# A change to a kernel

A Trainium2 kernel in Tile. Each change is traced through the code before it is run; then its result is given, and at the end why.

## The inputs

From the reference program:

~~~python
D_MODEL = 1024
BATCH = 1
SEQ = 512
DEPTH = 2
N_MIXERS = 2
N_ATTN_LAYERS = (DEPTH + 1) // 2
N_MLSTM_LAYERS = DEPTH // 2
DIL_CONFIGS = ((128, 1), (512, 4), (2048, 16))
N_GROUPS = len(DIL_CONFIGS)
ATTN_HEADS = 8
ATTN_HEAD_DIM = 128
ATTN_WIDTH = ATTN_HEADS * ATTN_HEAD_DIM
ATTN_IN_WIDTH = N_GROUPS * 3 * ATTN_WIDTH
ROT_DIM = ATTN_HEAD_DIM // 4
ROPE_THETA = 500000.0
BLOCK = 128
MLSTM_HEADS = 8
MLSTM_QK_DIM = D_MODEL // 2 // MLSTM_HEADS
MLSTM_V_DIM = D_MODEL // MLSTM_HEADS
QK_WIDTH = MLSTM_HEADS * MLSTM_QK_DIM
MLSTM_IN_WIDTH = 2 * QK_WIDTH + 2 * D_MODEL + 2 * MLSTM_HEADS
MLSTM_CHUNK = 64
CONV_WIDTH = 4
D_FF = -(-8 * D_MODEL // (3 * 256)) * 256
RMS_EPS = 1e-6
kernel_name = 'hybrid_dilated_attn_mlstm'
_drawn_inputs = setup_inputs
def setup_inputs(seed: int = 0) -> dict:
    key = jax.random.key(seed)
    ks = jax.random.split(key, 20)
    def dense(k, shape, fan_in):
        return jax.random.normal(k, shape, jnp.float32) * (fan_in ** -0.5)
    def gain(k, shape):
        return 1.0 + 0.05 * jax.random.normal(k, shape, jnp.float32)
    x = jax.random.normal(ks[0], (BATCH, SEQ, D_MODEL), jnp.float32)
    offset = jax.random.randint(ks[1], (BATCH, 1), 0, 4096, dtype=jnp.int32)
    positions = offset + jnp.arange(SEQ, dtype=jnp.int32)[None, :]
    return {
        'x': x,
        'positions': positions,
        'attn_norm': gain(ks[2], (N_ATTN_LAYERS, D_MODEL)),
        'attn_w_in': dense(ks[3], (N_ATTN_LAYERS, D_MODEL, ATTN_IN_WIDTH), D_MODEL),
        'attn_w_out': dense(ks[4], (N_ATTN_LAYERS, ATTN_WIDTH, D_MODEL), ATTN_WIDTH),
        'mlstm_norm': gain(ks[5], (N_MLSTM_LAYERS, D_MODEL)),
        'mlstm_w_in': dense(ks[6], (N_MLSTM_LAYERS, D_MODEL, MLSTM_IN_WIDTH), D_MODEL),
        'mlstm_conv_w': dense(ks[7], (N_MLSTM_LAYERS, CONV_WIDTH, 2 * QK_WIDTH), CONV_WIDTH),
        'mlstm_conv_b': 0.02 * jax.random.normal(ks[8], (N_MLSTM_LAYERS, 2 * QK_WIDTH), jnp.float32),
        'mlstm_ig_bias': 0.1 * jax.random.normal(ks[9], (N_MLSTM_LAYERS, MLSTM_HEADS), jnp.float32),
        'mlstm_fg_bias': 3.0 + 0.1 * jax.random.normal(ks[10], (N_MLSTM_LAYERS, MLSTM_HEADS), jnp.float32),
        'mlstm_head_gain': gain(ks[11], (N_MLSTM_LAYERS, D_MODEL)),
        'mlstm_w_out': dense(ks[12], (N_MLSTM_LAYERS, D_MODEL, D_MODEL), D_MODEL),
        'ffn_norm': gain(ks[13], (DEPTH, D_MODEL)),
        'ffn_w_in': dense(ks[14], (DEPTH, D_MODEL, 2 * D_FF), D_MODEL),
        'ffn_w_out': dense(ks[15], (DEPTH, D_FF, D_MODEL), D_FF),
        'final_norm': gain(ks[16], (D_MODEL,)),
    }
def setup_inputs(seed=0):
    import zlib
    import numpy as np
    out = dict(_drawn_inputs(seed))
    spreads = {}
    factors = {'attn_norm': 2.711,
     'mlstm_conv_b': 4.767,
     'mlstm_ig_bias': 200.0,
     'mlstm_fg_bias': 32.08,
     'mlstm_head_gain': 5.13}
    for name, (base, spread) in spreads.items():
        noise = np.random.default_rng([zlib.crc32(name.encode()), seed]).standard_normal(out[name].shape)
        drawn = base * np.exp(spread * noise) if base else spread * noise
        out[name] = jnp.asarray(drawn.astype(out[name].dtype))
    for name, factor in factors.items():
        out[name] = (out[name] * factor).astype(out[name].dtype)
    return out
~~~

## The kernel

This version passes the check below. Parts that the changes do not touch are left out, as marked.

~~~python
import itertools
import math
from contextlib import ExitStack
import numpy as np
import concourse.bass as bass
import concourse.tile as tile
from concourse import mybir
from concourse._compat import with_exitstack
F32 = mybir.dt.float32
F32R = mybir.dt.float32r
I32 = mybir.dt.int32
AF = mybir.ActivationFunctionType
ALU = mybir.AluOpType
AX = mybir.AxisListType
P = 128
SEQ = 512
D = 1024
KC = D // P
TB = SEQ // P
HEADS = 8
D_FF = 2816
FC = D_FF // P
EPS = 1e-6
NEG = -1e30
QK_SCALE = 128.0 ** -0.5
TWO_PI = 2.0 * math.pi
ROUND = 1.5 * 2.0 ** 23
# ... lines 28 to 30 left out
PT_BUFS = 4
W_BUFS = 3
SPLITS = [(0, 0), (0, 1), (1, 0)]
K_ID, K_MA, K_M2, K_GA, K_GB, K_MC, K_MB, K_INV, K_SGN, K_END = (
    0, 128, 384, 512, 640, 768, 772, 776, 777, 778)
def shape_constants():
# ... lines 37 to 49 left out
    c[:, K_INV] = np.tile(inv, 8)
    c[:, K_SGN] = np.where(np.arange(P) % 32 < 16, -1.0, 1.0)
    return c
@with_exitstack
def tile_hybrid_dilated_attn_mlstm(
# ... lines 55 to 57 left out
):
# ... lines 59 to 61 left out
    def pool(stack, name, **kw):
        return stack.enter_context(tc.tile_pool(name=name, bufs=1, **kw))
# ... lines 64 to 66 left out
    ps = pool(ctx, "psum", space=bass.MemoryType.PSUM)
    def tap(name, ap):
        if dbg is not None and name in dbg:
            nc.sync.dma_start(dbg[name], ap.bitcast(F32) if ap.dtype == F32R else ap)
    cst = cp.tile([P, K_END], F32, name="cst")
# ... lines 72 to 77 left out
    attn_rows = cp.tile([KC, P], F32, name="attn_rows")
    nc.scalar.dma_start(attn_rows, attn_norm.rearrange("a (r p) -> (a r) p", p=P))
    ones = cp.tile([P, P], F32, name="ones")
    nc.vector.memset(ones, 1.0)
    warm = cp.tile([P, 1], F32, name="warm")
    nc.scalar.activation(warm, ones[:, 0:1], AF.Sin)
    cols = cp.tile([P, 80], F32, name="cols")
    rows = cp.tile([80 - KC, P], F32, name="rows")
    row_of = {"attn": 0}
    def load_rows():
        r0 = KC
        nc.gpsimd.dma_start(cst[:, P:], consts[:, P:])
        for key, src in (
            ("mlstm", mlstm_norm[0:1]), ("ffn", ffn_norm), ("head", mlstm_head_gain[0:1]),
            ("convb", mlstm_conv_b[0:1]), ("convw", mlstm_conv_w[0]),
        ):
            flat = src.rearrange("a (r p) -> (a r) p", p=P)
            n = flat.shape[0]
            row_of[key] = r0
            nc.gpsimd.dma_start(rows[r0 - KC:r0 - KC + n, :], flat)
            r0 += n
    def transpose_rows():
        tp = ps.tile([P, 512], F32, tag="t", name="rowsT", bufs=1)
        nc.tensor.transpose(tp[:, :80 - KC], rows, ident[:80 - KC, :80 - KC])
        nc.vector.tensor_copy(cols[:, KC:], tp[:, :80 - KC])
    def col(key, i):
        return cols[:, row_of[key] + i:row_of[key] + i + 1]
    later = []
    tick = [0]
    order = itertools.count()
    def defer(n, fn):
        later.append((tick[0] + n, next(order), fn))
    def advance():
        tick[0] += 1
        run_deferred(lambda t: t <= tick[0])
    def run_deferred(due=lambda t: True):
        while True:
            ready = sorted((e for e in later if due(e[0])), key=lambda e: e[:2])
            if not ready:
                return
            later.remove(ready[0])
            ready[0][2]()
    def acc_tile(name):
        return ps.tile([P, 512], F32, tag="acc", name=name, bufs=3)
    def rsqrt_newton(tp_pool, v, n, name, y=None):
        if y is None:
            y = tp_pool.tile([P, n], F32, tag="rs_y%d" % n, name=name + "_y", bufs=2)
        a = tp_pool.tile([P, n], F32, tag="rs_a%d" % n, name=name + "_a", bufs=2)
        nc.vector.tensor_single_scalar(a.bitcast(I32), v.bitcast(I32), 1, op=ALU.arith_shift_right)
        nc.vector.tensor_scalar(y.bitcast(I32), a.bitcast(I32), -1, 0x5F3759DF, op0=ALU.mult, op1=ALU.add)
        for _ in range(3):
            nc.vector.scalar_tensor_tensor(a, y, -0.5, y, op0=ALU.mult, op1=ALU.mult)
            nc.vector.tensor_tensor(a, a, v, op=ALU.mult)
            nc.vector.scalar_tensor_tensor(y, a, 1.5, y, op0=ALU.add, op1=ALU.mult)
        return y
    def load_chunk(src, shape, name):
        n = int(np.prod(shape[1:]))
        view = lambda t: t[:, :n].rearrange("p (a b) -> p a b", a=shape[1])
        raw = wp.tile([P, 1024], F32, tag="wraw", name=name + "_w", bufs=W_BUFS)
        if isinstance(src, list):
            w = n // shape[1] // len(src)
            for i, s in enumerate(src):
                nc.sync.dma_start(view(raw)[:, :, i * w:(i + 1) * w], s)
        else:
            nc.sync.dma_start(view(raw), src)
        return raw, n, view, name
    def split_chunk(chunk):
        raw, n, view, name = chunk
        hi = wp.tile([P, 1024], F32R, tag="whi", name=name + "_h", bufs=W_BUFS)
        lo = wp.tile([P, 1024], F32R, tag="wlo", name=name + "_l", bufs=W_BUFS)
        nc.scalar.activation(hi[:, :n], raw[:, :n], AF.Copy)
        nc.vector.tensor_tensor(lo[:, :n], raw[:, :n], hi[:, :n].bitcast(F32), op=ALU.subtract)
        return view(hi), view(lo)
    def split_weights(src, shape, name):
        return split_chunk(load_chunk(src, shape, name))
    def weight_chunk(w2d, ch, c0, n, name):
        rows = slice(ch * 4 * P, (ch * 4 + n) * P)
        if isinstance(w2d, list):
            src = [w[rows, c:c + P].rearrange("(k p) n -> p k n", p=P) for w, c in w2d]
        else:
            src = w2d[rows, c0:c0 + 256].rearrange("(k p) n -> p k n", p=P)
        return load_chunk(src, [P, n, 256], name)
    def split_act(hi, lo, src, gain):
        if gain is None:
            nc.scalar.activation(hi, src, AF.Copy)
            nc.vector.tensor_tensor(lo, src, hi.bitcast(F32), op=ALU.subtract)
        else:
            nc.scalar.activation(hi, src, AF.Copy, scale=gain)
            nc.vector.scalar_tensor_tensor(lo, src, gain, hi.bitcast(F32), op0=ALU.mult, op1=ALU.subtract)
    def x_tiles(name):
        hi = [xp.tile([P, SEQ], F32R, tag="xh%d" % k, name="%s_h%d" % (name, k)) for k in range(KC)]
        lo = [xp.tile([P, SEQ], F32R, tag="xl%d" % k, name="%s_l%d" % (name, k)) for k in range(KC)]
        return hi, lo
    def project(pairs, w2d, c0, nk, evac, name, hook=None, ready=()):
        hi, lo = pairs
        acc = [acc_tile("%s_%d" % (name, m)) for m in range(2)]
        for ch in range((nk + 3) // 4):
            n = min(4, nk - 4 * ch)
            whl = ready[ch] if ready else split_chunk(weight_chunk(w2d, ch, c0, n, "%s_k%d" % (name, ch)))
            for m in range(2):
                for k in range(n):
                    kk = 4 * ch + k
                    for a, b in SPLITS:
                        nc.tensor.matmul(
                            acc[m], whl[a][:, k, m * P:(m + 1) * P], (hi, lo)[b][kk],
                            start=(kk == 0 and (a, b) == SPLITS[0]),
                            stop=(kk == nk - 1 and (a, b) == SPLITS[-1]))
                if 4 * ch + n == nk:
                    if hook is not None and m == 0:
                        hook()
                    evac(m, acc[m])
            advance()
    def project_tokens(pairs, w2d, c0, evac, name, tok=lambda t, tb: t[:, tb * P:(tb + 1) * P]):
        acc = [acc_tile("%s_%d" % (name, m)) for m in range(2)]
        for ch in range(KC // 4):
            whl = split_chunk(weight_chunk(w2d, ch, c0, 4, "%s_k%d" % (name, ch)))
            for m in range(2):
                for i in range(2):
                    for k in range(4):
                        kk = ch * 4 + k
                        for a, b in SPLITS:
                            nc.tensor.matmul(
                                acc[m][:, i * 256:(i + 1) * 256],
                                tok(pairs[a][kk], 2 * m + i), whl[b][:, k, :],
                                start=(kk == 0 and i == 0 and (a, b) == SPLITS[0]),
                                stop=(kk == KC - 1 and (a, b) == SPLITS[-1]),
                                skip_group_check=True)
                if ch == KC // 4 - 1:
                    evac(m, acc[m])
            advance()
    def transpose_into(dst_ps, i, src, n=P):
        nc.tensor.transpose(dst_ps[:, i * n:(i + 1) * n], src, ident)
    def inverse_rms(v, name, box=None):
        r = npl.tile([P, TB], F32, tag="rtok", name=name + "r", bufs=2)
        rbc = npl.tile([P, SEQ], F32, tag="rbc", name=name + "rbc")
        parts = {}
        def finish():
            nc.vector.tensor_scalar(v, v, 1.0 / D, EPS, op0=ALU.mult, op1=ALU.add)
            rsqrt_newton(npl, v, TB, name + "r", r)
            dg = parts["dg"] = npl.tile([P, SEQ], F32, tag="ssum", name=name + "dg")
            for tb in range(TB):
                nc.vector.tensor_scalar(dg[:, tb * P:(tb + 1) * P], ident, r[:, tb:tb + 1], None, op0=ALU.mult)
        def hook():
            bp = ps.tile([P, 512], F32, tag="t", name=name + "bc", bufs=1)
            nc.tensor.matmul(bp, ones, parts["dg"], start=True, stop=True)
            nc.vector.tensor_copy(rbc, bp)
        if box is None:
            finish()
        else:
            box["finish"] = finish
        return rbc, r, hook
    w_in = attn_w_in[0]
    hp = pool(ctx, "h")
    npl = pool(ctx, "norm")
    h = [hp.tile([P, SEQ], F32, name="h%d" % k) for k in range(KC)]
    with ExitStack() as actx:
        ap = pool(actx, "attn")
        first_w = []
        def tok_tile(name):
            return ap.tile([P, 2, SEQ], F32, tag="qk", name=name, bufs=8)
        xt = {}
        for hf in range(2):
# ... lines 240 to 244 left out
            first_w.append(weight_chunk(w_in, hf, 0, 4, "first%d" % hf))
        pair = x_tiles("xa")
        banks = [("s", 2), ("o", 2), ("s", 2), ("o", 2), ("t", 1), ("acc", 3), ("s", 2), ("o", 2)]
        xps = {}
        def x_in(k):
            tag, bufs = banks[k]
            tp = xps[k] = ps.tile([P, 512], F32, tag=tag, name="xT%d" % k, bufs=bufs)
            for tb in range(TB):
                transpose_into(tp, tb, xt[k // 4, tb // 2][:, tb % 2, (k % 4) * P:(k % 4 + 1) * P])
            if k == 0:
                tp0 = ps.tile([P, 512], F32, tag="t", name="arT", bufs=1)
                nc.tensor.transpose(tp0[:, :KC], attn_rows, ident[:KC, :KC])
                nc.vector.tensor_copy(cols[:, :KC], tp0[:, :KC])
            split_act(pair[0][k], pair[1][k], tp, col("attn", k))
        def x_keep(k):
            nc.vector.tensor_copy(h[k], xps[k])
# ... lines 261 to 274 left out
        ss = ap.tile([P, 2, TB], F32, name="x_ss")
        for hf in range(2):
            for tb in range(TB):
                sq = npl.tile([P, SEQ], F32, tag="sq", name="x_sq", bufs=2)
                nc.scalar.activation(sq, xt[hf, tb // 2][:, tb % 2, :], AF.Square, accum_out=ss[:, hf, tb:tb + 1])
        v = npl.tile([P, TB], F32, tag="rs_v4", name="xv", bufs=2)
        nc.vector.tensor_tensor(v, ss[:, 0], ss[:, 1], op=ALU.add)
        rbc, rtok, bc_hook = inverse_rms(v, "x")
        rdil = ap.tile([P, TB], F32, name="rdil")
        def dilated_rstd():
            ex = ap.tile([P, TB, 4], F32, name="rdil_ex")
            nc.vector.tensor_tensor(ex, rtok.unsqueeze(2).to_broadcast([P, TB, 4]),
                                    cst[:, K_MC:K_MC + 4].unsqueeze(1).to_broadcast([P, TB, 4]), op=ALU.mult)
            tp = ps.tile([P, 512], F32, tag="t", name="rdil_ps", bufs=1)
            nc.tensor.matmul(tp[:, :16], cst[:, K_GA:K_GA + P], ex.rearrange("p b c -> p (b c)"),
                             start=True, stop=True)
            ex2 = ap.tile([P, 4, TB], F32, name="rdil_ex2")
            nc.vector.tensor_tensor(ex2, tp[:, :16].rearrange("p (b c) -> p c b", b=TB),
                                    cst[:, K_MB:K_MB + 4].unsqueeze(1).to_broadcast([P, 4, TB]), op=ALU.mult)
            nc.vector.tensor_reduce(rdil, ex2, axis=AX.X, op=ALU.add)
        defer(5, transpose_rows)
        defer(5, dilated_rstd)
        R = 32
        cosn = ap.tile([R, SEQ], F32, name="cosn")
        sinn = ap.tile([R, SEQ], F32, name="sinn")
        cosp = ap.tile([R, SEQ], F32, name="cosp")
        sinp = ap.tile([R, SEQ], F32, name="sinp")
        def permuted(t):
            return t.rearrange("p (j c) -> p c j", c=4)
        def grouped(t):
            return t.rearrange("p (c j) -> p c j", c=4)
        posi = ap.tile([R, SEQ], I32, tag="rt", name="posi", bufs=2)
        nc.gpsimd.dma_start(posi, positions[0:1, :].to_broadcast([R, SEQ]))
        load_rows()
        def rope_tables():
            ang = ap.tile([R, SEQ], F32, tag="p0", name="ang", bufs=2)
            nc.vector.tensor_copy(ang, posi)
            nc.vector.tensor_scalar(ang, ang, cst[:R, K_INV:K_INV + 1], None, op0=ALU.mult)
            n = ap.tile([R, SEQ], F32, tag="p0", name="turns", bufs=2)
# ... lines 314 to 328 left out
        def rotate(t, cos, sin):
            sh = ap.tile([R, 2, SEQ], F32, tag="rt", name="rot", bufs=2)
            nc.vector.stream_shuffle(sh, t[:R], shift)
            cb = cos.unsqueeze(1).to_broadcast([R, 2, SEQ])
            sb = sin.unsqueeze(1).to_broadcast([R, 2, SEQ])
            nc.gpsimd.tensor_tensor(t[:R], t[:R], cb, op=ALU.mult)
            nc.vector.tensor_tensor(sh, sh, sb, op=ALU.mult)
            nc.vector.tensor_tensor(t[:R], t[:R], sh, op=ALU.add)
        o_heads = [ap.tile([P, SEQ], F32, name="oT%d" % k) for k in range(HEADS)]
        def attention_pair(pr):
            nm = "a%d" % pr
            mx = ap.tile([P, 3, 2, 4], F32, tag="mx", name=nm + "mx", bufs=2)
            own = ap.tile([P, 2, 2, 2, 4], F32, tag="own", name=nm + "own", bufs=2)
            oth = ap.tile([P, 2, 2, 2, 4], F32, tag="oth", name=nm + "oth", bufs=2)
            p0, p12, pts, vt = {}, {}, {}, []
            def scores(g, i, q, k):
                if g == 0:
                    p0[i] = ap.tile([P, 7, P], F32, tag="p0", name="%sp0_%d" % (nm, i), bufs=2)
                    for b2 in range(2):
                        sp = ps.tile([P, 512], F32, tag="s", name="%ss0" % nm, bufs=2)
# ... lines 349 to 360 left out
                else:
                    if g == 1:
                        p12[i] = ap.tile([P, 8, P], F32, tag="p12", name="%sp12_%d" % (nm, i), bufs=2)
                    sp = ps.tile([P, 512], F32, tag="s", name="%ss%d" % (nm, g), bufs=2)
# ... lines 365 to 370 left out
            def exponentials():
                nc.vector.tensor_copy(own[:, 0, 0], mx[:, 0])
                nc.vector.tensor_tensor(own[:, 0, 1], mx[:, 1], mx[:, 2], op=ALU.max)
                nb = ap.tile([P, 2, 2, 4], F32, tag="nb", name=nm + "nb", bufs=2)
                nc.vector.tensor_scalar(nb, own[:, 0], -QK_SCALE, None, op0=ALU.mult)
                dn = ap.tile([P, 2, 2, 4], F32, tag="dn", name=nm + "dn", bufs=2)
# ... lines 377 to 388 left out
            def exchange(o):
# ... lines 390 to 392 left out
                ex = ap.tile([P, 2, 2, 4, 4], F32, tag="ex", name=nm + "ex", bufs=2)
# ... lines 394 to 398 left out
                xps = ps.tile([P, 512], F32, tag="t", name=nm + "xps", bufs=1)
                nc.tensor.matmul(xps[:, :64], perm, ex.rearrange("p s i b c -> p (s i b c)"), start=True, stop=True)
                ex2 = ap.tile([P, 4, 4, 4], F32, tag="ex2", name=nm + "ex2", bufs=2)
# ... lines 402 to 406 left out
            def weigh():
                exchange(0)
                exchange(1)
                cf = ap.tile([P, 16], F32, tag="cf", name=nm + "cf", bufs=2)
                ee = ap.tile([P, 2, 16], F32, tag="ee", name=nm + "ee", bufs=2)
# ... lines 412 to 431 left out
            def transposes(i):
                pts[i] = []
                for src, n0, n1 in ((p0[i], 0, 4), (p0[i], 4, 7), (p12[i], 0, 4), (p12[i], 4, 8)):
                    tp = ps.tile([P, 512], F32, tag="s", name=nm + "pT", bufs=2)
                    for j in range(n0, n1):
                        transpose_into(tp, j - n0, src[:, j, :])
                    t = ap.tile([P, 512], F32, tag="pt", name=nm + "pTs", bufs=PT_BUFS)
                    w = (n1 - n0) * P
                    nc.scalar.activation(t[:, :w], tp[:, :w], AF.Copy)
                    pts[i].append(t)
            def values(i):
                pt = pts[i]
                hs = slice(i * P, (i + 1) * P)
                op = ps.tile([P, 512], F32, tag="o", name=nm + "o", bufs=2)
# ... lines 446 to 458 left out
            for g in range(3):
                base = g * 3 * D + pr * 256
                qk = []
                for part in range(2):
                    t = tok_tile("%sg%d_%s" % (nm, g, "qk"[part]))
                    def evac(m, acc, t=t, g=g):
                        if g == 0:
                            nc.vector.tensor_tensor(t[:, m, :], acc, rbc, op=ALU.mult)
                        else:
                            nc.vector.tensor_tensor(grouped(t[:, m, :]), permuted(acc), permuted(rbc), op=ALU.mult)
# ... lines 469 to 475 left out
                if pr == 0 and g == 0:
                    tap("q00", qk[0][:, 0, :])
                for i in range(2):
                    defer(2, lambda g=g, i=i, qk=qk: scores(g, i, *qk))
            defer(2, exponentials)
            late = 0 if pr == HEADS // 2 - 1 else 1
            defer(4 + late, weigh)
            defer(5 + late, lambda: transposes(0))
            defer(6 + late, lambda: values(0))
            defer(6 + late, lambda: transposes(1))
            defer(7 + late, lambda: values(1))
            for g in range(3):
                v = ap.tile([P, TB, 256], F32, tag="v", name="%sv%d" % (nm, g), bufs=4)
                vt.append(v)
                def evac_v(m, acc, v=v, g=g):
                    for i in range(2):
                        tb = 2 * m + i
                        nc.scalar.activation(v[:, tb, :], acc[:, i * 256:(i + 1) * 256], AF.Copy,
                                             scale=(rdil if g else rtok)[:, tb:tb + 1])
                kw = dict(tok=lambda t, c: permuted(t)[:, c, :]) if g else {}
                project_tokens(pair, w_in, g * 3 * D + 2 * D + pr * 256, evac_v, "%sg%dv" % (nm, g), **kw)
        for pr in range(HEADS // 2):
            attention_pair(pr)
        pair = x_tiles("ao")
        for k in range(HEADS - 2):
            split_act(pair[0][k], pair[1][k], o_heads[k], None)
        run_deferred()
        tap("o0", o_heads[0])
        for k in range(HEADS - 2, HEADS):
            split_act(pair[0][k], pair[1][k], o_heads[k], None)
    def add_to_h(c):
        def evac(m, acc):
            nc.vector.tensor_tensor(h[2 * c + m], acc, h[2 * c + m], op=ALU.add)
        return evac
    def out_project(pairs, w2d, nk, name):
        for c in range(KC // 2):
            project(pairs, w2d, c * 256, nk, add_to_h(c), "%s%d" % (name, c))
    out_project(pair, attn_w_out[0], KC, "awo")
    tap("h1", h[0])
    def norm(key, k0, name):
        pair = x_tiles(name)
        ssum = npl.tile([P, SEQ], F32, tag="ssum", name=name + "ssum")
        for k in range(KC):
            split_act(pair[0][k], pair[1][k], h[k], col(key, k0 + k))
            if k == 0:
                nc.scalar.activation(ssum, h[k], AF.Square)
            else:
                sq = npl.tile([P, SEQ], F32, tag="sq", name=name + "sq", bufs=2)
                nc.scalar.activation(sq, h[k], AF.Square)
                nc.vector.tensor_tensor(ssum, ssum, sq, op=ALU.add)
        v = npl.tile([P, TB], F32, tag="rs_v4", name=name + "v", bufs=2)
        box = {}
        def sums():
            sp = ps.tile([P, 512], F32, tag="t", name=name + "ss", bufs=1)
            for tb in range(TB):
                nc.tensor.matmul(sp[:, tb:tb + 1], ssum[:, tb * P:(tb + 1) * P], ones[:, 0:1],
                                 start=True, stop=True)
            nc.vector.tensor_copy(v, sp[:, :TB])
            box["finish"]()
        rbc, r, hook = inverse_rms(v, name, box)
        defer(1, sums)
        return pair, rbc, r, hook
    def ffn_in(layer, fp, pair, rbc, hook):
        wi = ffn_w_in[layer]
        ah = [fp.tile([P, SEQ], F32R, name="f%dah%d" % (layer, j)) for j in range(FC)]
        al = [fp.tile([P, SEQ], F32R, name="f%dal%d" % (layer, j)) for j in range(FC)]
        for j in range(FC):
            nm = "f%dj%d" % (layer, j)
            box = {}
            def evac(m, acc, j=j, nm=nm, box=box):
                t = fp.tile([P, SEQ], F32, tag="gu%d" % m, name=nm + "gu", bufs=2)
                nc.vector.tensor_tensor(t, acc, rbc, op=ALU.mult)
                if m == 0:
                    nc.scalar.activation(t, t, AF.Silu)
                    box["g"] = t
                else:
                    nc.gpsimd.tensor_tensor(t, t, box["g"], op=ALU.mult)
                    split_act(ah[j], al[j], t, None)
            project(pair, [(wi, j * P), (wi, D_FF + j * P)], 0, KC, evac, nm, hook=None if j else hook)
        return ah, al
    pair, rbc, _, hook = norm("ffn", 0, "n1")
    with ExitStack() as fctx:
        fp = pool(fctx, "ffn0")
        a = ffn_in(0, fp, pair, rbc, hook)
        tap("rbc1", rbc)
        out_project(a, ffn_w_out[0], FC, "fo")
    tap("h2", h[0])
    pair, rbc, rtok, hook = norm("mlstm", 0, "n2")
    w_in2 = mlstm_w_in[0]
    with ExitStack() as mctx:
        mp = pool(mctx, "mlstm")
        H = HEADS
        blk = lambda t: t.rearrange("p (b s) -> p b s", b=TB)
        FB = 32 * (TB - 1) + H
        def y_tile(k, name):
            return mp.tile([P, SEQ], F32, tag="my%d" % k, name=name)
        qk = [mp.tile([P, SEQ], F32, name="mqk%d" % k) for k in range(KC)]
        pre = [mp.tile([P, SEQ + 3], F32, name="pre%d" % i) for i in range(2)]
        for t in pre:
            nc.gpsimd.memset(t[:, 0:3], 0.0)
        def project_qk(c, hook=None):
            def evac(m, acc):
                nc.vector.tensor_tensor(pre[m][:, 3:], acc, rbc, op=ALU.mult)
            project(pair, w_in2, c * 256, KC, evac, "mqk%d" % c, hook=hook)
        def convolve(c):
            for m in range(2):
                j = 2 * c + m
                u = mp.tile([P, SEQ], F32, tag="conv", name="conv%d" % j, bufs=2)
                nc.vector.tensor_scalar(u, pre[m][:, 0:SEQ], col("convw", j), None, op0=ALU.mult)
                for w in range(1, 4):
                    nc.vector.scalar_tensor_tensor(u, pre[m][:, w:w + SEQ], col("convw", w * KC + j), u,
                                                   op0=ALU.mult, op1=ALU.add)
                nc.scalar.activation(qk[j], u, AF.Silu, bias=col("convb", j))
        graw = mp.tile([P, KC, 2 * H], F32, name="graw")
        nc.scalar.dma_start(graw, w_in2[:, 3 * D:3 * D + 2 * H].rearrange("(k p) n -> p k n", p=P))
        bias2 = mp.tile([H, 2], F32, name="gbias")
        nc.scalar.dma_start(bias2[:, 0:1], mlstm_ig_bias.rearrange("o h -> h o"))
        nc.scalar.dma_start(bias2[:, 1:2], mlstm_fg_bias.rearrange("o h -> h o"))
        sel = mp.tile([32 + H, H, P], F32R, name="sel")
        nc.gpsimd.memset(sel.bitcast(F32), 0.0)
        for p_ in (0, 32):
            s = slice(p_, p_ + H)
            nc.vector.tensor_copy(sel[s], ident[s, s].unsqueeze(2).to_broadcast([H, H, P]))
        gacc = acc_tile("gates")
        def gates():
            gh = wp.tile([P, KC, P], F32R, tag="whi", name="gates_h", bufs=W_BUFS)
            nc.gpsimd.memset(gh.bitcast(F32), 0.0)
            for o in range(2):
                s = slice(32 * o, 32 * o + H)
                w = graw[:, :, o * H:(o + 1) * H]
                nc.scalar.activation(gh[:, :, s], w, AF.Copy)
                nc.vector.tensor_tensor(gh[:, :, 64 + 32 * o:64 + 32 * o + H], w, gh[:, :, s].bitcast(F32),
                                        op=ALU.subtract)
            for k in range(KC):
                for b_ in range(2):
                    nc.tensor.matmul(gacc, gh[:, k, :], pair[b_][k], start=(k == 0 and b_ == 0),
                                     stop=(k == KC - 1 and b_ == 1))
        defer(1, gates)
        fblk = mp.tile([FB, P], F32, name="fblk")
        eblk = mp.tile([FB, P], F32, name="eblk")
        zblk = mp.tile([FB, P], F32, name="zblk")
        z2blk = mp.tile([FB, P], F32, name="z2blk")
        nc.gpsimd.memset(fblk, 0.0)
        keep, carry, ig, lf, t0, bl, mt = (y_tile(7 - i, "row%d" % i)[:H] for i in range(7))
        nc.gpsimd.memset(keep, 1.0)
        nc.gpsimd.memset(blk(keep)[:, :, 0:1], 0.0)
        nc.gpsimd.memset(carry, 0.0)
        mneg = mp.tile([32 + H, SEQ], F32R, name="mneg")
        nc.gpsimd.memset(mneg.bitcast(F32), 0.0)
        project_qk(0, hook)
        ve = nc.vector
        for t_, p_ in ((lf, 32), (t0, 96)):
            ve.tensor_tensor(t_, gacc[p_:p_ + H, :], rbc[p_:p_ + H, :], op=ALU.mult)
        for b in range(TB):
            ve.scalar_tensor_tensor(fblk[32 * b:32 * b + H], blk(lf)[:, b], bias2[:, 1:2], blk(t0)[:, b],
                                    op0=ALU.add, op1=ALU.add)
        ve.scalar_tensor_tensor(eblk, fblk, -1.0, fblk, op0=ALU.mult, op1=ALU.min)
        nc.scalar.activation(eblk, eblk, AF.Exp)
        for t_, p_ in ((ig, 0), (t0, 64)):
            ve.tensor_tensor(t_, gacc[p_:p_ + H, :], rbc[p_:p_ + H, :], op=ALU.mult)
        ve.scalar_tensor_tensor(ig, ig, bias2[:, 0:1], t0, op0=ALU.add, op1=ALU.add)
        ve.tensor_scalar(zblk, eblk, 2.0, None, op0=ALU.add)
        ve.reciprocal(zblk, zblk)
        ve.tensor_tensor(zblk, zblk, eblk, op=ALU.mult)
        ve.tensor_tensor(z2blk, zblk, zblk, op=ALU.mult)
        ve.tensor_scalar(eblk, z2blk, -2.0 / 17, -2.0 / 15, op0=ALU.mult, op1=ALU.add)
        ve.tensor_tensor(eblk, eblk, z2blk, op=ALU.mult)
        for c in (13, 11, 9, 7, 5, 3):
            ve.scalar_tensor_tensor(eblk, eblk, -2.0 / c, z2blk, op0=ALU.add, op1=ALU.mult)
        ve.scalar_tensor_tensor(eblk, eblk, -2.0, zblk, op0=ALU.add, op1=ALU.mult)
        for b in range(TB):
            s = slice(32 * b, 32 * b + H)
            ve.scalar_tensor_tensor(blk(lf)[:, b], fblk[s], 0.0, eblk[s], op0=ALU.min, op1=ALU.add)
        tap("lf", lf)
        ve.tensor_tensor_scan(bl, keep, lf, 0.0, op0=ALU.mult, op1=ALU.add)
        ve.tensor_tensor(ig, ig, bl, op=ALU.subtract)
        ve.tensor_copy(blk(carry)[:, 1:, 0:1], blk(bl)[:, :TB - 1, P - 1:P])
        ve.tensor_tensor_scan(mt, carry, ig, 0.0, op0=ALU.add, op1=ALU.max)
        ve.tensor_scalar(mneg[:H], mt, -1.0, None, op0=ALU.mult)
        ve.scalar_tensor_tensor(mneg[32:32 + H], mt, -1.0, mneg[:H].bitcast(F32), op0=ALU.mult, op1=ALU.subtract)
        emn = lf
        ve.tensor_tensor(emn, mt, bl, op=ALU.add)
        tap("mm", emn)
        nc.scalar.activation(emn, emn, AF.Exp, scale=-1.0)
        npair = TB * (TB + 1) // 2
        brow = mp.tile([H, npair, P], F32, name="brow")
        bcol = mp.tile([P, npair + TB, H], F32, name="bcol")
        pidx = {}
        i = 0
        for kb in range(TB):
            for qb in range(kb, TB):
                pidx[kb, qb] = i
                if qb == kb:
                    nc.gpsimd.tensor_copy(brow[:, i], ig[:, kb * P:(kb + 1) * P])
                else:
                    nc.gpsimd.tensor_scalar(brow[:, i], brow[:, i - 1], bl[:, qb * P - 1:qb * P], None, op0=ALU.add)
                i += 1
        def exponents():
            tp = ps.tile([P, 512], F32, tag="t", name="bT", bufs=1)
            for i in range(npair):
                nc.tensor.transpose(tp[:, i * H:(i + 1) * H], brow[:, i], ident[:H, :H])
            for b in range(TB):
                i = npair + b
                nc.tensor.transpose(tp[:, i * H:(i + 1) * H], emn[:, b * P:(b + 1) * P], ident[:H, :H])
            nc.vector.tensor_copy(bcol.rearrange("p a b -> p (a b)"), tp[:, :(npair + TB) * H])
        convolve(0)
        for c in range(1, KC // 2):
            project_qk(c)
            convolve(c)
        tap("mq0", qk[0])
        stacks = {}
        def stack(p):
            ql = mp.tile([P, SEQ], F32R, tag="ql", name="ql%d" % p, bufs=2)
            for i in range(2):
                own, oth = slice(i * 64, i * 64 + 64), slice(64 - i * 64, 128 - i * 64)
                q, k = qk[p][own], qk[4 + p][own]
                ks = mp.tile([P, SEQ], F32R, tag="ks%d" % i, name="ks%d_%d" % (p, i), bufs=2)
                qs = mp.tile([P, SEQ], F32R, tag="qs%d" % i, name="qs%d_%d" % (p, i), bufs=2)
                nc.scalar.activation(ks[own], k, AF.Copy)
                nc.vector.tensor_tensor(ks[oth], k, ks[own].bitcast(F32), op=ALU.subtract)
                nc.scalar.activation(qs[own], q, AF.Copy)
                nc.scalar.activation(qs[oth], q, AF.Copy)
                nc.vector.tensor_tensor(ql[own], q, qs[own].bitcast(F32), op=ALU.subtract)
                stacks[2 * p + i] = (ks, qs, ks[own], ql[own])
        vaug = mp.tile([P, TB, H, P + 1], F32, name="vaug")
        for tb in range(TB):
            nc.gpsimd.memset(vaug[:, tb, :, P:P + 1], 1.0)
        y = [None] * H
        sms, nums, yts = {}, {}, {}
        def weights(hh):
            nm = "m%d" % hh
            ks, qs, khi, qlo = stacks[hh]
            nb = ps.tile([P, 512], F32, tag="t", name=nm + "nb", bufs=1)
            nc.tensor.matmul(nb, sel[:, hh, :], mneg, start=True, stop=True)
            tmp = mp.tile([P, TB, P], F32, tag="dtmp", name=nm + "d", bufs=2)
            nc.vector.tensor_tensor(tmp, blk(nb), mask_causal_t.unsqueeze(1).to_broadcast([P, TB, P]), op=ALU.add)
            sm = []
            for kb in range(TB):
                w = SEQ - kb * P
                e = mp.tile([P, w], F32, tag="e%d" % kb, name=nm + "e", bufs=2)
                bias = lambda qb: bcol[:, pidx[kb, qb], hh:hh + 1]
                nc.scalar.activation(e[:, :P], tmp[:, kb, :], AF.Exp, bias=bias(kb))
                for qb in range(kb + 1, TB):
                    o = (qb - kb) * P
                    nc.scalar.activation(e[:, o:o + P], nb[:, qb * P:(qb + 1) * P], AF.Exp, bias=bias(qb))
                sp = ps.tile([P, 512], F32, tag="s", name=nm + "s", bufs=2)
                nc.tensor.matmul(sp[:, :w], ks[:, kb * P:(kb + 1) * P], qs[:, kb * P:], start=True, stop=False)
                nc.tensor.matmul(sp[:, :w], khi[:, kb * P:(kb + 1) * P], qlo[:, kb * P:], start=False, stop=True)
                nc.vector.scalar_tensor_tensor(e, sp[:, :w], 0.125, e, op0=ALU.mult, op1=ALU.mult)
                sm.append(e)
            sms[hh] = sm
        def numerators(hh):
            nm = "m%d" % hh
            sm = sms[hh]
            num = [ps.tile([P, 512], F32, tag="o", name=nm + "num", bufs=2) for _ in range(2)]
            nv = lambda qb: num[qb // 2][:, (qb % 2) * 256:(qb % 2) * 256 + P + 1]
            for qb in range(TB):
                for kb in range(qb + 1):
                    o = (qb - kb) * P
                    nc.tensor.matmul(nv(qb), sm[kb][:, o:o + P], vaug[:, kb, hh, :],
                                     start=(kb == 0), stop=(kb == qb))
            rr = mp.tile([P, TB], F32, tag="rr", name=nm + "rr", bufs=2)
            aa = mp.tile([P, TB], F32, tag="aa", name=nm + "aa", bufs=2)
            s2 = mp.tile([P, TB], F32, tag="s2", name=nm + "s2", bufs=2)
            for t in range(2):
                den = num[t].rearrange("p (a b) -> p a b", a=2)[:, :, P]
                nc.vector.tensor_copy(rr[:, 2 * t:2 * t + 2], den)
            nc.vector.scalar_tensor_tensor(aa, rr, -1.0, rr, op0=ALU.mult, op1=ALU.max)
            nc.vector.tensor_tensor(aa, aa, bcol[:, npair:, hh], op=ALU.max)
            nc.vector.reciprocal(rr, aa)
            for qb in range(TB):
                junk = mp.tile([P, P], F32, tag="junk", name=nm + "j", bufs=2)
                nc.scalar.activation(junk, nv(qb)[:, :P], AF.Square, scale=rr[:, qb:qb + 1],
                                     accum_out=s2[:, qb:qb + 1])
            nc.vector.tensor_scalar(s2, s2, 1.0 / P, EPS, op0=ALU.mult, op1=ALU.add)
            rq = rsqrt_newton(mp, s2, TB, nm + "rq")
            nc.vector.tensor_tensor(rr, rr, rq, op=ALU.mult)
            yt = mp.tile([P, SEQ], F32, tag="yt", name=nm + "yt", bufs=2)
            for qb in range(TB):
                nc.vector.tensor_scalar(yt[:, qb * P:(qb + 1) * P], nv(qb)[:, :P], rr[:, qb:qb + 1], None,
                                        op0=ALU.mult)
            yts[hh] = yt
        def outputs(hh):
            tp = ps.tile([P, 512], F32, tag="t", name="m%dyT" % hh, bufs=1)
            for qb in range(TB):
                transpose_into(tp, qb, yts[hh][:, qb * P:(qb + 1) * P])
            y[hh] = y_tile(hh, "y%d" % hh)
            nc.scalar.activation(y[hh], tp, AF.Copy)
        exponents()
        stack(0)
        for hh, at in enumerate((0, 1, 3, 5, 6, 8, 9, 11)):
            if hh % 2 == 0 and hh:
                defer(at - 2, lambda hh=hh: stack(hh // 2))
            defer(at, lambda hh=hh: weights(hh))
            defer(at + 3, lambda hh=hh: numerators(hh))
            defer(at + 4, lambda hh=hh: outputs(hh))
        for pr in range(H // 2):
            def evac_v(m, acc, pr=pr):
                for i in range(2):
                    tb = 2 * m + i
                    nc.scalar.activation(
                        vaug[:, tb, 2 * pr:2 * pr + 2, 0:P],
                        acc[:, i * 256:(i + 1) * 256].rearrange("p (h d) -> p h d", h=2),
                        AF.Copy, scale=rtok[:, tb:tb + 1])
            project_tokens(pair, w_in2, D + pr * 256, evac_v, "mv%d" % pr)
        ypair = x_tiles("yo")
        hg = mp.tile([P, H], F32, name="halfgain")
        nc.vector.tensor_scalar(hg, cols[:, row_of["head"]:row_of["head"] + H], 0.5, None, op0=ALU.mult)
        for c in range(KC // 2):
            def evac(m, acc, c=c):
                j = 2 * c + m
                t = mp.tile([P, SEQ], F32, tag="conv", name="og%d" % j, bufs=2)
                nc.vector.tensor_tensor(t, acc, rbc, op=ALU.mult)
                nc.scalar.activation(t, t, AF.Tanh, scale=0.5)
                nc.vector.scalar_tensor_tensor(y[j], t, 1.0, y[j], op0=ALU.add, op1=ALU.mult)
            project(pair, w_in2, 2 * D + c * 256, KC, evac, "mo%d" % c)
        run_deferred()
        tap("y0", y[0])
        for j in range(H):
            split_act(ypair[0][j], ypair[1][j], y[j], hg[:, j:j + 1])
    out_project(ypair, mlstm_w_out[0], KC, "mwo")
    tap("h3", h[0])
    pair, rbc, _, hook = norm("ffn", KC, "n3")
    with ExitStack() as fctx:
        fp = pool(fctx, "ffn1")
        gbc = fp.tile([P, D], F32, name="gbc")
        nc.gpsimd.dma_start(gbc, final_norm.unsqueeze(0).to_broadcast([P, D]))
        a = ffn_in(1, fp, pair, rbc, hook)
        ht = [[None, None] for _ in range(TB)]
        for tb in range(TB):
            for n in range(2):
                i = tb * 2 + n
                tp = ps.tile([P, 512], F32, tag="t", name="hT%d" % i, bufs=1)
                for k in range(4):
                    transpose_into(tp, k, h[4 * n + k][:, tb * P:(tb + 1) * P])
                t = xp.tile([P, SEQ], F32, tag="xh%d" % i, name="ht%d" % i)
                nc.scalar.activation(t, tp, AF.Copy)
                ht[tb][n] = t
        wo = ffn_w_out[1]
        NCH = FC // 2
        fss = fp.tile([P, TB, 3], F32, name="fss")
        nc.gpsimd.memset(fss, 0.0)
        tail = 3
        for n in range(2):
            acc = ([acc_tile("fin%d" % i) for i in range(3)] + [ps.tile([P, 512], F32, tag="t", name="fin3", bufs=1)]
                   if n == 0 else
                   [ps.tile([P, 512], F32, tag=tg, name="fin4", bufs=2) for tg in ("s", "s", "o", "o")]
# ... lines 823 to 826 left out
            def mm(whl, ch, i, tb, cs):
                for k in range(2):
                    kk = 2 * ch + k
                    for a_, b_ in SPLITS:
                        nc.tensor.matmul(acc[i][:, cs], a[a_][kk][:, tb * P:(tb + 1) * P], whl[b_][:, k, cs],
                                         start=(kk == 0 and (a_, b_) == SPLITS[0]),
                                         stop=(kk == FC - 1 and (a_, b_) == SPLITS[-1]))
            def load(ch):
                src = wo[ch * 2 * P:(ch + 1) * 2 * P, n * 512:(n + 1) * 512].rearrange("(k p) n -> p k n", p=P)
                return split_weights(src, [P, 2, 512], "fw%d_%d" % (n, ch))
            for ch in range(NCH - tail):
                whl = load(ch)
# ... lines 839 to 841 left out
            for at, tb, cs in tiles:
                for i in range(tail):
                    mm(last[i], NCH - tail + i, at, tb, cs)
                t = ht[tb][n][:, cs]
                nc.vector.tensor_tensor(t, acc[at][:, cs], t, op=ALU.add)
                junk = npl.tile([P, SEQ], F32, tag="sq", name="fsq", bufs=2)
                part = n + (cs.start > 0)
                nc.scalar.activation(junk[:, cs], t, AF.Square, accum_out=fss[:, tb, part:part + 1])
                nc.gpsimd.tensor_tensor(t, t, gbc[:, n * 512 + cs.start:n * 512 + cs.stop], op=ALU.mult)
                if n == 1 and cs.stop == 512:
                    v = npl.tile([P, 1], F32, tag="rs_v1", name="fv%d" % tb, bufs=2)
# ... lines 853 to 855 left out
                    t0, t1 = ht[tb]
                    nc.scalar.activation(t0, t0, AF.Copy, scale=r)
                    nc.scalar.dma_start(out[tb * P:(tb + 1) * P, 0:512], t0)
                    nc.vector.tensor_scalar(t1, t1, r, None, op0=ALU.mult)
                    nc.sync.dma_start(out[tb * P:(tb + 1) * P, 512:1024], t1)
_INS = ['x', 'positions', 'attn_norm', 'attn_w_in', 'attn_w_out', 'mlstm_norm', 'mlstm_w_in',
        'mlstm_conv_w', 'mlstm_conv_b', 'mlstm_ig_bias', 'mlstm_fg_bias', 'mlstm_head_gain',
        'mlstm_w_out', 'ffn_norm', 'ffn_w_in', 'ffn_w_out', 'final_norm']
def kernel(**inputs):
# ... lines 865 to 870 left out
    for name, a in feed:
        arrays[f"in_{name}_dram"] = a
        args.append(nc.dram_tensor(f"in_{name}_dram", a.shape, mybir.dt.from_np(a.dtype), kind="ExternalInput").ap())
    args.append(nc.dram_tensor("out_0_dram", (1, SEQ, D), F32, kind="ExternalOutput").ap())
    with _tile.TileContext(nc) as tc:
        tile_hybrid_dilated_attn_mlstm(tc, *args)
    r = _run(nc, [arrays], core_ids=[0])
    return r.results[0]["out_0_dram"]
~~~

## The check

Each version is built for the chip and then run in the instruction-level simulator with its race detector on. The run must end, and the outputs must be finite and agree with the reference within bounds. A version can fail by a data race, a semaphore race, a deadlock, NaN or inf, wrong values, a read of memory that it has not written, or a refusal by the build. The simulator fills memory that was never written with NaN and refuses most reads of bytes that still belong to an earlier tile. Tile gives a tile its slot at its first write; tiles of one tag take their slots in the order in which the code first writes them, while other ready work may be reordered; a deadlock over slots is found when the kernel is built.

## Change 1, to the kernel above

~~~diff
--- before.py
+++ after.py
@@ -142,6 +142,9 @@
             nc.sync.dma_start(view(raw), src)
         return raw, n, view, name
     def split_chunk(chunk):
+        with tc.high_priority(offset=60):
+            return split_chunk_(chunk)
+    def split_chunk_(chunk):
         raw, n, view, name = chunk
         hi = wp.tile([P, 1024], F32R, tag="whi", name=name + "_h", bufs=W_BUFS)
         lo = wp.tile([P, 1024], F32R, tag="wlo", name=name + "_l", bufs=W_BUFS)
@@ -586,6 +589,18 @@
                     nc.vector.scalar_tensor_tensor(u, pre[m][:, w:w + SEQ], col("convw", w * KC + j), u,
                                                    op0=ALU.mult, op1=ALU.add)
                 nc.scalar.activation(qk[j], u, AF.Silu, bias=col("convb", j))
+        vaug = mp.tile([P, TB, H, P + 1], F32, name="vaug")
+        for tb in range(TB):
+            nc.gpsimd.memset(vaug[:, tb, :, P:P + 1], 1.0)
+        def project_v(pr):
+            def evac(m, acc):
+                for i in range(2):
+                    tb = 2 * m + i
+                    nc.scalar.activation(
+                        vaug[:, tb, 2 * pr:2 * pr + 2, 0:P],
+                        acc[:, i * 256:(i + 1) * 256].rearrange("p (h d) -> p h d", h=2),
+                        AF.Copy, scale=rtok[:, tb:tb + 1])
+            project_tokens(pair, w_in2, D + pr * 256, evac, "mv%d" % pr)
         graw = mp.tile([P, KC, 2 * H], F32, name="graw")
         nc.scalar.dma_start(graw, w_in2[:, 3 * D:3 * D + 2 * H].rearrange("(k p) n -> p k n", p=P))
         bias2 = mp.tile([H, 2], F32, name="gbias")
@@ -610,7 +625,6 @@
                 for b_ in range(2):
                     nc.tensor.matmul(gacc, gh[:, k, :], pair[b_][k], start=(k == 0 and b_ == 0),
                                      stop=(k == KC - 1 and b_ == 1))
-        defer(1, gates)
         fblk = mp.tile([FB, P], F32, name="fblk")
         eblk = mp.tile([FB, P], F32, name="eblk")
         zblk = mp.tile([FB, P], F32, name="zblk")
@@ -622,7 +636,10 @@
         nc.gpsimd.memset(carry, 0.0)
         mneg = mp.tile([32 + H, SEQ], F32R, name="mneg")
         nc.gpsimd.memset(mneg.bitcast(F32), 0.0)
-        project_qk(0, hook)
+        base = tick[0]
+        project_v(0)
+        gates()
+        hook()
         ve = nc.vector
         for t_, p_ in ((lf, 32), (t0, 96)):
             ve.tensor_tensor(t_, gacc[p_:p_ + H, :], rbc[p_:p_ + H, :], op=ALU.mult)
@@ -666,9 +683,9 @@
             for qb in range(kb, TB):
                 pidx[kb, qb] = i
                 if qb == kb:
-                    nc.gpsimd.tensor_copy(brow[:, i], ig[:, kb * P:(kb + 1) * P])
+                    ve.tensor_copy(brow[:, i], ig[:, kb * P:(kb + 1) * P])
                 else:
-                    nc.gpsimd.tensor_scalar(brow[:, i], brow[:, i - 1], bl[:, qb * P - 1:qb * P], None, op0=ALU.add)
+                    ve.tensor_scalar(brow[:, i], brow[:, i - 1], bl[:, qb * P - 1:qb * P], None, op0=ALU.add)
                 i += 1
         def exponents():
             tp = ps.tile([P, 512], F32, tag="t", name="bT", bufs=1)
@@ -678,11 +695,7 @@
                 i = npair + b
                 nc.tensor.transpose(tp[:, i * H:(i + 1) * H], emn[:, b * P:(b + 1) * P], ident[:H, :H])
             nc.vector.tensor_copy(bcol.rearrange("p a b -> p (a b)"), tp[:, :(npair + TB) * H])
-        convolve(0)
-        for c in range(1, KC // 2):
-            project_qk(c)
-            convolve(c)
-        tap("mq0", qk[0])
+        project_v(1)
         stacks = {}
         def stack(p):
             ql = mp.tile([P, SEQ], F32R, tag="ql", name="ql%d" % p, bufs=2)
@@ -697,9 +710,6 @@
                 nc.scalar.activation(qs[oth], q, AF.Copy)
                 nc.vector.tensor_tensor(ql[own], q, qs[own].bitcast(F32), op=ALU.subtract)
                 stacks[2 * p + i] = (ks, qs, ks[own], ql[own])
-        vaug = mp.tile([P, TB, H, P + 1], F32, name="vaug")
-        for tb in range(TB):
-            nc.gpsimd.memset(vaug[:, tb, :, P:P + 1], 1.0)
         y = [None] * H
         sms, nums, yts = {}, {}, {}
         def weights(hh):
@@ -761,23 +771,21 @@
                 transpose_into(tp, qb, yts[hh][:, qb * P:(qb + 1) * P])
             y[hh] = y_tile(hh, "y%d" % hh)
             nc.scalar.activation(y[hh], tp, AF.Copy)
-        exponents()
-        stack(0)
-        for hh, at in enumerate((0, 1, 3, 5, 6, 8, 9, 11)):
-            if hh % 2 == 0 and hh:
-                defer(at - 2, lambda hh=hh: stack(hh // 2))
-            defer(at, lambda hh=hh: weights(hh))
-            defer(at + 3, lambda hh=hh: numerators(hh))
-            defer(at + 4, lambda hh=hh: outputs(hh))
-        for pr in range(H // 2):
-            def evac_v(m, acc, pr=pr):
-                for i in range(2):
-                    tb = 2 * m + i
-                    nc.scalar.activation(
-                        vaug[:, tb, 2 * pr:2 * pr + 2, 0:P],
-                        acc[:, i * 256:(i + 1) * 256].rearrange("p (h d) -> p h d", h=2),
-                        AF.Copy, scale=rtok[:, tb:tb + 1])
-            project_tokens(pair, w_in2, D + pr * 256, evac_v, "mv%d" % pr)
+        def at_tick(t, fn):
+            defer(base + t - tick[0], fn)
+        at_tick(8, exponents)
+        for p, t in enumerate((8, 11, 14, 17)):
+            at_tick(t, lambda p=p: stack(p))
+        for hh, t in enumerate((9, 10, 12, 13, 15, 16, 18, 19)):
+            at_tick(t, lambda hh=hh: weights(hh))
+            at_tick(t + 3, lambda hh=hh: numerators(hh))
+            at_tick(t + 4, lambda hh=hh: outputs(hh))
+        for c in (0, 2, 1, 3):
+            project_qk(c)
+            convolve(c)
+        tap("mq0", qk[0])
+        project_v(2)
+        project_v(3)
         ypair = x_tiles("yo")
         hg = mp.tile([P, H], F32, name="halfgain")
         nc.vector.tensor_scalar(hg, cols[:, row_of["head"]:row_of["head"] + H], 0.5, None, op0=ALU.mult)
~~~

### Trace

1. The hunks in order.
 - `split_chunk` becomes a wrapper running `split_chunk_` under `tc.high_priority(offset=60)`; it touches tags `whi` and `wlo` (3 slots each).
 - `vaug` and its ones column move up; `project_v(pr)` is new and reads `rtok`, using two `acc` banks of the three.
 - `defer(1, gates)` is removed.
 - `project_qk(0, hook)` is replaced by `base = tick[0]`, `project_v(0)`, `gates()`, `hook()`; this touches `gacc`, tag `t`, `rbc`.
 - `brow` is built on the vector engine instead of gpsimd.
 - The `convolve`/`project_qk` block is replaced here by `project_v(1)`.
 - The old place of `vaug` is removed.
 - `exponents`, `stack`, `weights`, `numerators` and `outputs` get absolute ticks through `at_tick`; the q/k projections run in the order 0, 2, 1, 3, followed by `project_v(2)` and `project_v(3)`.

2. Priority wrapper. Could a promoted split take a slot out of turn? `hi` and `lo` are still first written in code order within their tags, and the instructions keep their tracked dependencies. The wrapper returns the two views unchanged. How the scheduler weighs `offset=60` is not in the printed lines; nothing printed shows a cycle.

3. Is `rtok` written before `project_v(0)` reads it? `norm("mlstm", ...)` ends with `defer(1, sums)`, and no `advance()` lies between it and `base`. Let base = T. In `project_tokens`, chunk 0 ends with `advance()`, the tick becomes T+1, and `sums` runs: four matmuls, the copy to `v`, then `box["finish"]()`, which fills `r` by `rsqrt_newton(..., r)` and makes `parts["dg"]`. The evacuation is in chunk 1, `if ch == KC // 4 - 1`, after that. So `rtok` has a writer first.

4. `gates()` and `hook()` then run at T+2. `gacc` is first written after the two `mv0` banks, so three `acc` tiles fill three slots, and the next pair, `mv1`, reuses the `mv0` banks after their evacuation. `hook` finds `parts["dg"]` and writes `rbc` through `nc.vector.tensor_copy(rbc, bp)`. The `lf` and `t0` products read `rbc` and `gacc` later in the code. The removed hook argument therefore leaves no reader ahead of its writer.

5. `brow` on VectorE: `ig`, `bl` and `brow` are fp32 SBUF tiles on partitions 0 to 7, and the scalar is a `[8, 1]` column. The Trainium skill describes such a per-partition scalar as a normal VectorE operand. Each `brow[:, i - 1]` is written in the preceding trip, and Tile inserts the wait for that dependency.

6. The tick table must now be counted. Each `project_tokens` has KC//4 = 2 chunks, and each `project` with nk = 8 has (8+3)//4 = 2 chunks, with one `advance()` per chunk.
 - `project_v(0)`: T+1, T+2. `project_v(1)`: T+3, T+4.
 - `project_qk(0)`: T+5, T+6; then `convolve(0)` writes `qk[0]`, `qk[1]`.
 - `project_qk(2)`: T+7, T+8; then `convolve(2)` writes `qk[4]`, `qk[5]`.
 - `project_qk(1)`: T+9, T+10; then `qk[2]`, `qk[3]`.
 - `project_qk(3)`: T+11, T+12; then `qk[6]`, `qk[7]`.
 - `project_v(2)`: to T+14. `project_v(3)`: to T+16. The four `mo` projections: to T+24.

7. `at_tick(t, fn)` calls `defer(base + t - tick[0], fn)`, and `defer` adds `tick[0]` back, so the due tick is exactly T+t. `exponents` and `stack(0)` are due at T+8. `advance` runs every entry with `t <= tick[0]`, inside itself, before it returns.

8. What has been written when `stack(0)` runs? The last trip of `project_qk(2)` calls `evac(0)` and `evac(1)`, which fill only `pre[0]` and `pre[1]`, then `advance()` makes the tick T+8. Within that call `exponents` runs, then `stack(0)`. `project_qk(2)` has not returned, so `convolve(2)` has not been traced.

9. `stack(0)` takes `q, k = qk[p][own], qk[4 + p][own]`, here `qk[0]` and `qk[4]`. `qk[0]` came from `convolve(0)`. The only writer of `qk[4]` is `nc.scalar.activation(qk[j], u, AF.Silu, ...)` with j = 2·2+0, in `convolve(2)`. The first read, `nc.scalar.activation(ks[own], k, AF.Copy)`, therefore precedes every write of `qk[4]` in program order.

10. Could the scheduler put the write first? Tile derives its dependencies from the access order of the code, so the later `convolve(2)` write becomes a write-after-read behind `stack(0)`. The reordering keeps that edge. `qk[4]` belongs to `mqk4` in the fresh `mlstm` pool, with no other writer. Its bytes are unwritten or a former tile's at this read, on every schedule.

11. The other stacks. `stack(1)` at T+11 reads `qk[1]` and `qk[5]`, both done after T+8. `stack(2)` at T+14 reads `qk[2]`, `qk[6]`, done after T+12. `stack(3)` at T+17 reads `qk[3]`, `qk[7]`. These have writers; only pair 0 is early.

12. Later consumers. `numerators(0)` at T+12 reads heads 0 of `vaug`, ready; `numerators(4)` at T+18 follows `project_v(2)`. `numerators(0)` was deferred before `weights(2)`, so at T+12 the `e` tiles are read before the third use of their two slots. `outputs(7)` is due at T+23, and `y[7]` is used in the last `mo` chunk before T+24. These orders hold.

13. Weighing. The scheduling API in step 2 is unknown but shows no printed fault. The read of `qk[4]` in step 9 is certain and independent of timing; NaN spreading into `ks` would only be its consequence. The forecast is a read of never-written memory, in `stack(0)`.

Verdict before the run: it reads memory that it has not written, or goes out of bounds (chance of passing: 4 in 100).

### Result

The version read memory that it had not written, or went out of bounds.

~~~text
RuntimeError: Attempt to read data for sbuf tensor mqk4_6990 (id: 832) accessed memory that's potentially conflicting with
  - f0ah4_4585 (line 543, id: 511)
~~~

## Trying a fix

Step 9 found this. The tensor read, `mqk4_6990` (id 832), is `qk[4]`; `f0ah4_4585` (id 511, line 543) is the earlier FFN tile `ah[4]` whose bytes it occupies. `stack(0)` must follow `convolve(2)` yet precede `weights(0)`, so only its tick has to move.

~~~diff
--- before.py
+++ after.py
@@ -775,5 +775,5 @@
             defer(base + t - tick[0], fn)
         at_tick(8, exponents)
-        for p, t in enumerate((8, 11, 14, 17)):
+        for p, t in enumerate((9, 11, 14, 17)):
             at_tick(t, lambda p=p: stack(p))
         for hh, t in enumerate((9, 10, 12, 13, 15, 16, 18, 19)):
~~~

Tick 9 after `base` arrives in the first chunk of `project_qk(1)`, after `convolve(2)` has written `qk[4]`. `weights(0)` is also due then, but `stack(0)` was deferred first and `sorted` orders equal ticks by that counter. `stack(1)` to `stack(3)` already follow their convolutions, and no tile is added, so slots and space stay as they were. What remains is a hidden second fault, perhaps around the promoted splits; the recounted later ticks show none. Chance of passing: 90 in 100.

The patched version passed the check.

The pass confirms that the read of `qk[4]` was the fault and that tick 9 removes it; the patched version was not run on a chip. The patch cures it: `stack(0)` is now traced after `convolve(2)`. It gives up one tick of lead over `weights(0)`. Another place is `evac` in `project_qk`, which could convolve before `advance()`. The promoted splits, which stay in, passed only together with the rest.

## Why change 1 failed

Dependencies follow the order in which the code traces accesses, so a read traced ahead of its tile's only writer cannot be given that writer's data, whatever the schedule. In the original kernel every `convolve` was traced before the direct call `stack(0)`, and that protected these lines.

The result on a chip would be wrong too, though this was not run there: by the code, heads 0 and 1 would take their keys from whatever the bytes held.

The trace in hindsight. The forecast was right. Steps 6 to 9 decided it, and they hold. Step 10 left open "unwritten or a former tile's"; the message settles it as a former tile's. Step 13's "never-written memory" is true of the tile but loose about its bytes, and the message shows no NaN. The tick counts of steps 11 and 12 recount correctly, and the pass supports those later orders. Step 2 rested on an unprinted scheduling call; the patched version keeps that call and passes, so it causes no failure there, though how it weighs instructions remains unshown.

To carry over. When direct calls become tick-scheduled callbacks, count the ticks to the exact `advance()` that runs each one. Check that a writer placed after the enclosing call, such as `convolve` after `project_qk`, has already been traced.
